# A change to a kernel

A Trainium2 kernel in Tile for eight cores. Each change is traced through the code before it is run; then its result is given, and at the end why.

## The inputs

From the reference program:

~~~python
D_MODEL = 1024
BATCH = 1
SEQ = 2048
DEPTH = 1
DEC_BATCH = 1
DEC_SEQ = 256
PAST_LEN = 128
HEAD_DIM = D_MODEL // 16
N_HEADS = 8
N_KV_HEADS = 2
GQA_GROUP = N_HEADS // N_KV_HEADS
WINDOW = 128
BLOCK = 128
N_FOURIER_GROUPS = 4
FOURIER_GROUP_WIDTH = D_MODEL // 16
N_MEM = 256
N_MEM_HEADS = 4
ATTN_WIDTH = N_HEADS * HEAD_DIM
KV_WIDTH = N_KV_HEADS * HEAD_DIM
FOURIER_WIDTH = N_FOURIER_GROUPS * FOURIER_GROUP_WIDTH
MEM_WIDTH = N_MEM_HEADS * HEAD_DIM
MIX_WIDTH = ATTN_WIDTH + FOURIER_WIDTH + MEM_WIDTH
IN_WIDTH = ATTN_WIDTH + 2 * KV_WIDTH + FOURIER_WIDTH + MEM_WIDTH
D_FF = 4 * D_MODEL
EPS = 1e-6
NEG_INF = -1e30
kernel_name = "hymba_style_window_gqa_fnet_memory_encoder"
_drawn_inputs = setup_float32
def setup_float32(seed: int = 0) -> dict:
    key = jax.random.key(0)
    ks = jax.random.split(key, 16)
    f32 = jnp.float32
    def gain(k, shape):
        return 1.0 + 0.02 * jax.random.normal(k, shape, f32)
    return {
        'x_prompt': jax.random.normal(ks[0], (BATCH, SEQ, D_MODEL), f32),
        'x_sample': jax.random.normal(ks[1], (DEC_BATCH, DEC_SEQ, D_MODEL), f32),
        'mem_prompt': jax.random.normal(ks[2], (BATCH, N_MEM, D_MODEL), f32),
        'mem_sample': jax.random.normal(ks[3], (DEC_BATCH, N_MEM, D_MODEL), f32),
        'g_mix': gain(ks[4], (DEPTH, D_MODEL)),
        'w_in': jax.random.normal(ks[5], (DEPTH, D_MODEL, IN_WIDTH), f32) * D_MODEL ** -0.5,
        'g_mem': gain(ks[6], (DEPTH, D_MODEL)),
        'w_mem_kv': jax.random.normal(ks[7], (DEPTH, D_MODEL, 2 * MEM_WIDTH), f32) * D_MODEL ** -0.5,
        'sinks': 0.5 * jax.random.normal(ks[8], (DEPTH, N_HEADS), f32),
        'g_grp': gain(ks[9], (DEPTH, MIX_WIDTH)),
        'w_out': jax.random.normal(ks[10], (DEPTH, MIX_WIDTH, D_MODEL), f32) * MIX_WIDTH ** -0.5,
        'g_ffn': gain(ks[11], (DEPTH, D_MODEL)),
        'w_ff1': jax.random.normal(ks[12], (DEPTH, D_MODEL, D_FF), f32) * D_MODEL ** -0.5,
        'w_ff2': jax.random.normal(ks[13], (DEPTH, D_FF, D_MODEL), f32) * D_FF ** -0.5,
        'g_final': gain(ks[14], (D_MODEL,)),
    }
def setup_float32(seed=0):
    import zlib
    import numpy as np
    out = dict(_drawn_inputs(seed))
    spreads = {}
    factors = {'g_mix': 2.911,
     'g_mem': 4.924,
     'sinks': 36.392,
     'g_grp': 3.672,
     'g_ffn': 3.72,
     'g_final': 8.228}
    for name, (base, spread) in spreads.items():
        noise = np.random.default_rng([zlib.crc32(name.encode()), seed]).standard_normal(out[name].shape)
        drawn = base * np.exp(spread * noise) if base else spread * noise
        out[name] = __import__('jax').numpy.asarray(drawn.astype(out[name].dtype))
    for name, factor in factors.items():
        out[name] = (out[name] * factor).astype(out[name].dtype)
    return out
def setup_inputs():
    return {k: jnp.asarray(v).astype(jnp.bfloat16) for k, v in setup_float32(0).items()}
~~~

## The kernel

This version passes the check below. Parts that the changes do not touch are left out, as marked.

~~~python
import numpy as np
import ml_dtypes
import concourse.bass as bass
from concourse import mybir
from concourse.masks import make_identity
BF = mybir.dt.bfloat16
F32 = mybir.dt.float32
AF = mybir.ActivationFunctionType
ALU = mybir.AluOpType
AX = mybir.AxisListType
NPBF = ml_dtypes.bfloat16
CORES = ("core_a", "core_b", "hbm")
EPS = 1e-6
NEG = -1e30
K = 1024
def input_shard_spec():
    return {
        "x_prompt": (None, CORES, None),
        "x_sample": (None, CORES, None),
        "mem_prompt": (None, CORES, None),
        "mem_sample": (None, CORES, None),
    }
def _tables():
    w = np.arange(64)
    n = np.arange(1024)
    dft = np.zeros((8, 128, 8, 2, 256), np.float32)
    for r in range(8):
        for par in range(2):
            k = 256 * r + 2 * np.arange(128) + par
            ang = 2 * np.pi * (np.outer(n, k) % 2048) / 2048.0
            cs = np.concatenate([np.cos(ang), np.sin(ang)], axis=1) / np.sqrt(2048.0)
            dft[r, :, :, par] = cs.reshape(8, 128, 256).transpose(1, 0, 2)
    dfts = np.zeros((8, 128, 2, 64), np.float32)
    ns = np.arange(256)
    for r in range(8):
        ang = 2 * np.pi * ((np.outer(ns, 32 * r + np.arange(32))) % 256) / 256.0
        cs = np.concatenate([np.cos(ang), np.sin(ang)], axis=1) / np.sqrt(256.0)
        dfts[r] = cs.reshape(2, 128, 64).transpose(1, 0, 2)
    angw = 2 * np.pi * (np.outer(w, w) % 64) / 64.0
    cw = np.zeros((128, 256), np.float32)
    for g in range(2):
        s = slice(64 * g, 64 * g + 64)
        cw[s, 64 * g:64 * g + 64] = np.cos(angw) / 8.0
        cw[s, 128 + 64 * g:128 + 64 * g + 64] = -np.sin(angw) / 8.0
    q = np.arange(128)[:, None]
    c = np.arange(128)[None, :]
    left = np.where(c >= q, -(q + 128.0 - c), NEG)
    cen = -np.abs(c - q).astype(np.float32)
    right = np.where(c <= q, -(128.0 + c - q), NEG)
    dist = np.zeros((8, 128, 5, 128), np.float32)
    for r in range(8):
        dist[r, :, 0] = left
        dist[r, :, 1] = left if r > 0 else NEG
        dist[r, :, 2] = cen
        dist[r, :, 3] = right
        dist[r, :, 4] = right if r < 7 else NEG
    bs = np.zeros((8, 128, 256), np.float32)
    for r in range(8):
        qi = 32 * r + np.arange(32)[:, None]
        ki = np.arange(256)[None, :]
        d = np.abs(ki - qi)
        bs[r] = np.tile(np.where(d <= 128, -d, NEG), (4, 1))
    stack = np.tile(np.eye(32, dtype=np.float32), (4, 1))
    misc = np.concatenate([cw, stack], axis=1)
    own = np.concatenate([dist.reshape(8, 128, 640), bs, dfts.reshape(8, 128, 128)], axis=2)
    f = lambda a: np.ascontiguousarray(a.astype(NPBF))
    return f(dft.reshape(8, 128, 4096)), f(own), f(misc)
class Lazy:
    def __init__(self, pool, tag, bufs, shape, dt, psum=False):
        self.pool, self.tag, self.bufs, self.shape, self.dt, self.psum = pool, tag, bufs, shape, dt, psum
        self.t = None
        self.uses = []
    def __call__(self):
        if self.t is None:
            self.t = self.pool.tile(list(self.shape), self.dt, name=self.tag, tag=self.tag, bufs=self.bufs)
        return self.t
class Sched:
    def __init__(self, t0):
        self.steps, self.writer, self.readers, self.t0 = [], {}, {}, t0
    def __call__(self, eng, fn, r=(), w=(), at=0.0, late=0):
        i = len(self.steps)
        deps = set()
        for k in r:
            if k in self.writer:
                deps.add(self.writer[k])
            if isinstance(k, Lazy) and k.psum:
                deps.update(self.readers.get(k, ()))
        for k in w:
            if k in self.writer:
                deps.add(self.writer[k])
            deps.update(self.readers.get(k, ()))
        for k in r:
            self.readers.setdefault(k, set()).add(i)
        for k in w:
            self.writer[k] = i
            self.readers[k] = set()
        tiles = {(k[0] if isinstance(k, tuple) else k) for k in (*r, *w)}
        tiles = [k for k in tiles if isinstance(k, Lazy)]
        for k in tiles:
            k.uses.append(i)
        self.steps.append((eng, fn, deps, tiles, at, i + late))
        return i
    def run(self):
        n = len(self.steps)
        end, start, who = [None] * n, [None] * n, [None] * n
        free = {}
        rings = {}
        todo = list(range(n))
        todo.sort(key=lambda i: self.steps[i][5])
        while todo:
            best = None
            for i in todo:
                eng, fn, deps, tiles, at, prio = self.steps[i]
                if any(end[d] is None for d in deps):
                    continue
                for e, dur in eng.items():
                    t = max(at, free.get(e, self.t0))
                    for d in deps:
                        t = max(t, end[d] + (0.0 if who[d] == e else 0.2))
                    ok = True
                    for k in tiles:
                        ring = rings.setdefault((k.pool, k.tag), [])
                        if k not in ring and len(ring) >= k.bufs:
                            old = ring[-k.bufs]
                            if any(end[u] is None for u in old.uses):
                                ok = False
                                break
                            t = max(t, max(end[u] for u in old.uses) + 0.2)
                    if not ok:
                        continue
                    key = (t, prio, t + dur)
                    if len(eng) > 1:
                        key = (t + 0.5 * dur - 0.5 * min(eng.values()), prio, t + dur)
                    if best is None or key < best[0]:
                        best = (key, i, e, t, dur)
            assert best is not None, "no step can go"
            _, i, e, t, dur = best
            start[i], end[i], who[i] = t, t + dur, e
            free[e] = t + dur
            for k in self.steps[i][3]:
                ring = rings[(k.pool, k.tag)]
                if k not in ring:
                    ring.append(k)
            todo.remove(i)
        self.end = max(end)
        for i in sorted(range(n), key=lambda i: (start[i], i)):
            self.steps[i][1](who[i])
def kernel(tc, ins, outs):
    nc = tc.nc
    t_dft, t_own, t_misc = _tables()
    d_dft = nc.inline_tensor(t_dft)
    d_own = nc.inline_tensor(t_own)
    d_misc = nc.inline_tensor(t_misc)
    pid = nc.partition_id()
    groups = [list(range(8))]
    x_p = ins["x_prompt"][0]
    x_s = ins["x_sample"][0]
    w_in = ins["w_in"][0].rearrange("(k p) n -> p k n", p=128)
    w_mem = ins["w_mem_kv"][0].rearrange("(k p) n -> p k n", p=128)
    w_out = ins["w_out"][0].rearrange("(k p) n -> p k n", p=128)
    w_ff1 = ins["w_ff1"][0].rearrange("(k p) n -> p k n", p=128)
    w_ff2 = ins["w_ff2"][0].rearrange("(k p) n -> p k n", p=128)
    from contextlib import ExitStack
    with ExitStack() as es:
        big = es.enter_context(tc.tile_pool(name="big", bufs=1))
        per = es.enter_context(tc.tile_pool(name="per", bufs=1))
        wk = es.enter_context(tc.tile_pool(name="wk", bufs=2))
        st = es.enter_context(tc.tile_pool(name="st", bufs=2))
        ps = es.enter_context(tc.tile_pool(name="ps", bufs=2, space=bass.MemoryType.PSUM))
        def bank(tag, name, shape=(128, 512), dt=F32):
            return ps.tile(list(shape), dt, name=name, tag=tag, bufs=2)
        es.enter_context(tc.manual_schedule())
        turn = [0]
        def any_bank(name, shape=(128, 512), dt=F32):
            turn[0] += 1
            return bank(("S", "T", "A", "F")[turn[0] % 4], name, shape, dt)
        def hold(load, after, why):
            tc.add_manual_dep(load.ins, after.ins.name,
                              mybir.DependencyInfo(mybir.DependencyClass.Sync, mybir.DependencyReason.DATA), reason=why)
        B = lambda kb: int(kb * 1024)
        wkvu = big.tile([128, 8, 512], BF, name="wkvu", offset=B(28))
        wqr = big.tile([128, 8, 512], BF, name="wqr", offset=B(36))
        wq = big.tile([128, 8, 512], BF, name="wq", offset=B(44))
        wqm = big.tile([128, 8, 256], BF, name="wqm", offset=B(52))
        wmm = big.tile([128, 8, 512], BF, name="wmm", offset=B(56))
        xm = big.tile([64, K], BF, name="xm", offset=B(64))
        identf = big.tile([128, 128], F32, name="identf", offset=B(66))
        onesf = big.tile([128, 128], F32, name="onesf", offset=B(66.5))
        diag = big.tile([128, 2, 128], F32, name="diag", offset=B(67))
        RB = big.tile([128, 352], F32, name="RB", offset=B(68))
        RBq = big.tile([128, 288], F32, name="RBq", offset=B(70))
        junk_s = big.tile([128, K], BF, name="junk_s", offset=B(72))
        junk_v = big.tile([128, K], BF, name="junk_v", offset=B(74))
        Ga = big.tile([128, 8, 512], BF, name="Ga", offset=B(80))
        Gb = big.tile([128, 8, 640], BF, name="Gb", offset=B(88))
        G2 = big.tile([128, 8, 256], BF, name="G2", offset=B(98))
        dft = big.tile([128, 8, 2, 256], BF, name="dft", offset=B(102))
        uE = big.tile([128, 2, 4, 512], BF, name="uE", offset=B(120))
        zero = big.tile([128, 512], BF, name="zero", offset=B(110))
        hT = big.tile([128, 8, 288], BF, name="hT", offset=B(144))
        Ma = big.tile([128, 512], BF, name="Ma", offset=B(148.5))
        Mb = big.tile([128, 640], BF, name="Mb", offset=B(149.5))
        M2 = big.tile([128, 256], BF, name="M2", offset=B(150.75))
        mT = big.tile([128, 8, 64], BF, name="mT", offset=B(151.25))
        xt = per.tile([128, 2, K], BF, name="xt")
        xs = per.tile([32, K], BF, name="xs")
        grm = per.tile([8, 128], BF, name="grm")
        grk = per.tile([8, 128], BF, name="grk")
        gro = per.tile([16, 128], BF, name="gro")
        misc = per.tile([128, 288], BF, name="misc")
        own = per.tile([128, 1024], BF, name="own")
# ... lines 212 to 214 left out
        sink = per.tile([128, 8], F32, name="sink")
        sinks_s = per.tile([128, 2], F32, name="sinks_s")
        eps_t = per.tile([128, 1], F32, name="eps_t")
        ssx = per.tile([128, 3], F32, name="ssx")
        gmix = per.tile([128, 8], F32, name="gmix")
        gmem = per.tile([128, 8], F32, name="gmem")
        gcol = per.tile([128, 16], F32, name="gcol")
        ident_t = per.tile([128, 128], BF, name="ident")
        ident = ident_t[:]
        rsx = per.tile([128, 3], F32, name="rsx")
        kx = per.tile([128, 512], BF, name="kx")
        vx = per.tile([128, 4, 128], BF, name="vx")
        nsink = per.tile([128, 8], F32, name="nsink")
        nsink_s = per.tile([128, 2], F32, name="nsink_s")
        qsc = per.tile([128, 4], F32, name="qsc")
        nslope = per.tile([128, 2], F32, name="nslope")
        nc.scalar.dma_start(out=xt[:, 0, :], in_=x_p[0:128, :])
        nc.scalar.preload_act_table_set("natural_log_exp_and_others")
        nc.scalar.dma_start(out=grk[:], in_=ins["g_mem"][0].rearrange("(k p) -> k p", p=128))
        nc.sync.dma_start(out=grm[:], in_=ins["g_mix"][0].rearrange("(k p) -> k p", p=128))
        nc.sync.dma_start(out=xt[:, 1, :], in_=x_p[128:256, :])
        nc.sync.dma_start(out=wkvu[:, 0:4], in_=w_in[:, 0:4, 512:1024])
        nc.sync.dma_start(out=xs[:], in_=x_s[:, :])
        nc.sync.dma_start(out=wkvu[:, 4:8], in_=w_in[:, 4:8, 512:1024])
        nc.sync.dma_start(out=xm[0:32, :], in_=ins["mem_prompt"][0])
        nc.sync.dma_start(out=xm[32:64, :], in_=ins["mem_sample"][0])
        nc.sync.dma_start(out=wmm[:], in_=w_mem)
        nc.sync.dma_start(out=wqr[:], in_=w_in[:, :, 0:512])
        make_identity(nc, ident)
        ccm = tc.collective(replica_groups=groups, shared_outs=[Ga[:], Gb[:], G2[:]], sems=3)
        cc = ccm.__enter__()
        nc.gpsimd.dma_start(out=own[:, 0:640], in_=d_own[bass.ds(pid, 1), :, 0:640].rearrange("o p f -> p (o f)"))
        make_identity(nc, identf[:])
        nc.gpsimd.memset(onesf[:], 1.0)
# ... lines 249 to 261 left out
        def warm(n, cols=512):
            wu = any_bank("wu")
            for _ in range(n):
                nc.tensor.matmul(wu[:, 0:cols], lhsT=zero[:, 0:128], rhs=zero[:, 0:cols], start=True, stop=True)
        warm(6)
        def rstd(dst, ssq, width, power=-0.5):
            rows, n = ssq.shape
            ln = st.tile([128, n], F32, name="ln", tag=f"ln{n}", bufs=4)
            nc.scalar.activation(ln[0:rows], ssq, AF.Ln, bias=eps_t[0:rows], scale=1.0 / width)
            nc.scalar.activation(dst, ln[0:rows], AF.Exp, scale=power)
        nc.scalar.activation(junk_s[:], xt[:, 0], AF.Square, accum_out=ssx[:, 0:1])
        gp = any_bank("gp", (128, 8), BF)
        nc.tensor.transpose(gp[:], grm[:], ident[0:8, 0:8])
        nc.vector.tensor_copy(gmix[:], gp[:])
        for b in range(2):
            for k0, k1 in ((0, 5), (5, 8)):
                tp = any_bank("tp", (128, k1 - k0, 128), BF)
                for k in range(k0, k1):
                    nc.tensor.transpose(tp[:, k - k0], xt[:, b, 128 * k:128 * k + 128], ident)
                dst = hT[:, :, 128 * b:128 * b + 128]
                if k0 == 0:
                    nc.vector.tensor_tensor(dst[:, 0:k1], tp[:], gmix[:, 0:k1].unsqueeze(2).broadcast_to([128, k1, 128]),
                                            ALU.mult)
                else:
                    for k in range(k0, k1):
                        nc.scalar.activation(dst[:, k], tp[:, k - k0], AF.Copy, scale=gmix[:, k:k + 1])
        tp = any_bank("tp", (128, 8, 32), BF)
        for k in range(8):
# ... lines 290 to 294 left out
        ssm = per.tile([64, 1], F32, name="ssm")
        rsm = per.tile([64, 1], F32, name="rsm")
# ... lines 297 to 301 left out
        for kh in range(2):
# ... lines 303 to 306 left out
            if kh == 1:
                for i in range(3):
                    rows = 32 if i == 2 else 128
                    dg = st.tile([32, 32], F32, name="diag_s", bufs=1)[:] if i == 2 else diag[:, i]
                    nc.vector.tensor_scalar_mul(dg, identf[0:rows, 0:rows], rsx[0:rows, i:i + 1])
# ... lines 312 to 329 left out
        qT = big.tile([128, 4, 288], BF, name="qT", offset=B(136))
        qmT = big.tile([128, 2, 288], BF, name="qmT", offset=B(138.5))
        qTs = big.tile([128, 4, 32], BF, name="qTs", offset=B(143.75))
        kvm = big.tile([128, 4, 2, 256], BF, name="kvm", offset=B(128))
        ksm = big.tile([128, 4, 256], BF, name="ksm", offset=B(132))
        vm = big.tile([128, 2, 2, 256], BF, name="vm", offset=B(134))
        smv = big.tile([128, 2, 384], BF, name="smv", offset=B(140))
        PQ = big.tile([128, 2, 2, 256], BF, name="PQ", offset=B(141.5))
        PQs = big.tile([128, 2, 64], BF, name="PQs", offset=B(143.5))
        hA = per.tile([128, 8, 128], BF, name="hA")
        hB = per.tile([128, 8, 160], BF, name="hB")
        hx = [hA[:], hB[:, :, 0:128], hB[:, :, 128:160]]
        x1 = [xt[:, 0], xt[:, 1], xs[:]]
        junk = wk.tile([128, K], BF, name="junk", bufs=1)
        rf = [per.tile([128, 1], F32, name=f"rf{t}") for t in range(3)]
        negms = [st.tile([128, 8], F32, name=f"negm{b}", bufs=1) for b in range(2)]
        lsums = [st.tile([128, 8], F32, name=f"lsum{b}", bufs=1) for b in range(2)]
        h1 = {}
        wf1, wf2, wod = [], [], {}
        i0 = cc.remote_dma_broadcast_einops(Ga[:], Ma[:], remote_sem=cc.sems[0], repeat="R p f -> S p R f")
        ib = cc.remote_dma_broadcast_einops(Gb[:], Mb[:], remote_sem=cc.sems[2], repeat="R p f -> S p R f")
        rstd(rsm[:], ssm[:], K)
        gp = any_bank("gp2", (128, 8), BF)
# ... lines 353 to 357 left out
        dgm = st.tile([64, 64], F32, name="diag_m", bufs=1)
# ... lines 359 to 368 left out
        nc.vector.tensor_tensor(M2[:].rearrange("p (t m) -> p t m", t=4), pm[:],
                                RB[:, 288:352].unsqueeze(1).broadcast_to([128, 4, 64]), ALU.mult)
        i1 = cc.remote_dma_broadcast_einops(G2[:], M2[:], remote_sem=cc.sems[1], repeat="R p f -> S p R f")
        d = nc.sync.dma_start(out=wqm[:], in_=w_in[:, :, 1024:1280])
        g = nc.gpsimd.tensor_copy(kx[:, 128:384], Ma[:, 256:512])
        nc.gpsimd.tensor_copy(vx[:, 1:3], Ma[:, 0:256].rearrange("p (b f) -> p b f", b=2))
        hold(d, g, "the broadcasts go first")
        nc.sync.dma_start(out=dft[:], in_=d_dft[bass.ds(pid, 1), :, :].rearrange("o p f -> p (o f)"))
        nc.sync.dma_start(out=own[:, 640:1024], in_=d_own[bass.ds(pid, 1), :, 640:1024].rearrange("o p f -> p (o f)"))
        for gi in range(4):
            nc.gpsimd.tensor_copy(sinks_s[32 * gi:32 * gi + 32, :], sink[32 * gi:32 * gi + 32, gi:gi + 5:4])
# ... lines 380 to 386 left out
        def q_proj(j):
            p = any_bank("pq", (128, 288))
            for k in range(8):
                nc.tensor.matmul(p[:], lhsT=wq[:, k, 128 * j:128 * j + 128], rhs=hT[:, k, :], start=(k == 0), stop=(k == 7))
            nc.vector.scalar_tensor_tensor(qT[:, j], p[:], qsc[:, j:j + 1], RBq[:], ALU.mult, ALU.mult)
# ... lines 392 to 395 left out
        q_proj(0)
        lslot = (pid + 7) % 8
        rslot = (pid + 1) % 8
        T_X = 26.2
        S = Sched(25.0)
        pe = lambda cols, n=1: {"PE": cols / 1900.0 + 0.002 * n}
        PSUM_TAGS = dict(S=2, T=2, A=2, F=2)
        def psum(tag, shape=(128, 512), dt=F32):
            return Lazy(ps, tag, PSUM_TAGS[tag], shape, dt, psum=True)
        def work(tag, bufs, shape, dt):
            return Lazy(wk, tag, bufs, shape, dt)
        def copier(dst, src):
            return lambda e: (nc.scalar.copy(dst(), src()) if e == "ACT" else nc.vector.tensor_copy(dst(), src()))
        def fl(dve, act):
            return {"DVE": dve, "ACT": act}
        S({"Pool": 0.1}, lambda e: cc.wait_inc(cc.sems[0], i0, acquire=[Ga[:]]), w=["Ga"], at=T_X)
        S({"Pool": 0.46}, lambda e: (
            nc.gpsimd.tensor_copy(kx[:, 0:128], Ga[:, bass.ds(lslot, 1), 384:512].rearrange("p o f -> p (o f)")),
            nc.gpsimd.tensor_copy(kx[:, 384:512], Ga[:, bass.ds(rslot, 1), 256:384].rearrange("p o f -> p (o f)"))),
          r=["Ga"], w=["kx"])
        S({"Pool": 0.46}, lambda e: (
            nc.gpsimd.tensor_copy(vx[:, 0, :], Ga[:, bass.ds(lslot, 1), 128:256].rearrange("p o f -> p (o f)")),
            nc.gpsimd.tensor_copy(vx[:, 3, :], Ga[:, bass.ds(rslot, 1), 0:128].rearrange("p o f -> p (o f)"))),
          r=["Ga"], w=["vx"])
        S({"Pool": 0.1}, lambda e: cc.wait_inc(cc.sems[2], ib, acquire=[Gb[:]]), w=["G"], at=T_X + 3.6)
        def rec_attn(b, hp):
            negm, l = negms[b], lsums[b]
            Ps = []
            for kv in range(2):
# ... lines 425 to 428 left out
                P = work("P", 4, (128, 384), BF)
                Ps.append(P)
                def f_s(e, Sp=Sp, rs=rs):
                    nc.tensor.matmul(Sp()[:], lhsT=qT[rs, hp, 128 * b:128 * b + 128],
                                     rhs=kx[rs, 128 * b:128 * b + 384], start=True, stop=True)
                def f_m(e, Sp=Sp, sc=sc, h=h):
                    bb = dist[:, 1:4, :] if b == 0 else dist[:, 0:5:2, :]
                    nc.vector.tensor_tensor_reduce(
                        sc()[:].rearrange("p (c k) -> p c k", c=3), Sp()[:].rearrange("p (c k) -> p c k", c=3), bb,
                        -(2.0 ** -(h + 1)), nsink[:, h:h + 1], ALU.add, ALU.min, negm[:, h:h + 1])
                def f_e(e, sc=sc, P=P, h=h):
                    nc.scalar.activation(P()[:], sc()[:], AF.Exp, bias=negm[:, h:h + 1], scale=-1.0,
                                         accum_out=l[:, h:h + 1])
# ... lines 442 to 447 left out
                def f_t(e, kv=kv):
                    for c in range(3):
                        nc.tensor.transpose(pt()[:, kv, c], Ps[kv]()[:, 128 * c:128 * c + 128], ident)
                S(pe(384, 3), f_t, r=[Ps[kv]], w=[(pt, kv)])
            S(fl(0.47, 0.69), copier(lambda: pT()[:], lambda: pt()[:]), r=[(pt, 0), (pt, 1)], w=[pT])
            def f_v(e):
                for kv in range(2):
                    h = 4 * kv + hp
                    for c in range(3):
                        nc.tensor.matmul(pos[b]()[:, h], lhsT=pT()[:, kv, c], rhs=vx[:, b + c, 64 * kv:64 * kv + 64],
                                         start=(c == 0), stop=(c == 2))
# ... lines 459 to 473 left out
        def rec_norm(t, key, src, o, wd):
            rows = 32 if t == 2 else 128
            ssq = Lazy(st, "ssy", 6, (128, 1), F32)
            ln = Lazy(st, "lny", 6, (128, 1), F32)
            r = Lazy(st, "rsy", 6, (128, 1), F32)
            def f(e):
                nc.scalar.activation(junk[0:rows, 0:wd], src(), AF.Square, accum_out=ssq()[0:rows])
                nc.scalar.activation(ln()[0:rows], ssq()[0:rows], AF.Ln, bias=eps_t[0:rows], scale=1.0 / wd)
                nc.scalar.activation(r()[0:rows], ln()[0:rows], AF.Exp, scale=-0.5)
            S({"ACT": 0.55 + wd / 1200.0}, f, r=[key], w=[ssq, ln, r])
            engs = {"DVE": 0.13 + wd / 1920.0}
            if not key.psum:
                engs["Pool"] = 0.15 + wd / 700.0
            S(engs, lambda e: (nc.gpsimd if e == "Pool" else nc.vector).tensor_scalar_mul(
                ybs[t]()[0:rows, o:o + wd], src(), r()[0:rows]), r=[key, r], w=[(ybs[t], o)])
        def rec_transposed(t, keys, src, gofs, tag, rounds):
            rows = 32 if t == 2 else 128
            for k0 in range(0, 8, 4):
                tp = psum(tag, (128, 4, rows), BF)
                def f_t(e, tp=tp, k0=k0):
                    for k in range(k0, k0 + 4):
                        nc.tensor.transpose(tp()[:, k - k0], src()[0:rows, 128 * k:128 * k + 128], ident[0:rows, 0:rows])
                def f_c(e, tp=tp, k0=k0):
                    if e == "DVE":
                        nc.vector.tensor_tensor(hx[t][:, k0:k0 + 4], tp()[:],
                                                gcol[:, gofs + k0:gofs + k0 + 4].unsqueeze(2)
                                                .broadcast_to([128, 4, rows]), ALU.mult)
                    else:
                        for k in range(k0, k0 + 4):
                            nc.scalar.activation(hx[t][:, k], tp()[:, k - k0], AF.Copy,
                                                 scale=gcol[:, gofs + k:gofs + k + 1])
                S(pe(4 * rows, 4), f_t, r=list(keys(k0)), w=[tp])
                S(fl(0.07 + 4 * rows / 960.0, 4 * (0.145 + rows / 1200.0)), f_c, r=[tp], w=[("hx", t, k0, rounds)])
        def rec_out(t):
            rec_transposed(t, lambda k0: [(ybs[t], 0)] if k0 == 0 else [(ybs[t], 512), (ybs[t], 768)], lambda: ybs[t]()[:],
                           0, "FTT"[t], 0)
            hk = [("hx", t, 0, 0), ("hx", t, 4, 0)]
            if t < 2:
                for n in range(2):
# ... lines 513 to 515 left out
                        def f(e, p=p, s=s, kq=kq):
                            for k in range(kq, kq + 2):
                                nc.tensor.matmul(p()[:], lhsT=hx[t][:, k], rhs=wod["wo"][:, k, s], start=(k == 0),
                                                 stop=(k == 7))
                        S(pe(1024, 2), f, r=hk + ["wo"], w=[(p, kq)])
                    S({"DVE": 0.61}, lambda e, p=p, s=s: nc.vector.tensor_add(x1[t][:, s], p()[:], x1[t][:, s]),
                      r=[(p, kq) for kq in range(0, 8, 2)], w=[("x1", t, n)])
            else:
                part = work("tokrow", 3, (128, K), BF)
                for n in range(2):
                    p = psum("S")
                    s = slice(512 * n, 512 * n + 512)
                    def f(e, p=p, s=s):
                        for k in range(8):
                            j = k % 4
                            nc.tensor.matmul(p()[32 * j:32 * j + 32, :], lhsT=hx[2][:, k], rhs=wod["wo"][:, k, s],
                                             start=(k < 4), stop=(k >= 4), tile_position=(0, 32 * j))
# ... lines 533 to 541 left out
        def rec_ffn_in(t):
            rec_transposed(t, lambda k0: [("x1", t, k0 // 4)] + [("hx", t, a, 0) for a in (0, 4)], lambda: x1[t], 8,
                           "FTT"[t], 1)
        def rec_mem(t):
            rows = 32 if t == 2 else 128
            cs = slice(128 * t, 128 * t + rows)
            s = 1 if t == 2 else 0
            negm = Lazy(st, "negmm", 3, (128, 4), F32)
            l = Lazy(st, "lsumm", 3, (128, 4), F32)
            P = work("Pm", 2, (128, 4, 256), BF)
# ... lines 552 to 556 left out
                def f_s(e, Sp=Sp, rs=rs):
                    for j in range(2):
                        nc.tensor.matmul(Sp()[:, j], lhsT=qmT[rs, j, cs], rhs=kvm[rs, j, s], start=True, stop=True)
                def f_m(e, Sp=Sp, r=r):
                    nc.vector.tensor_reduce(negm()[0:rows, 2 * r:2 * r + 2], Sp()[:], AX.X, ALU.max, negate=True)
                def f_e(e, Sp=Sp, r=r):
                    for j in range(2):
                        i = 2 * r + j
                        nc.scalar.activation(P()[0:rows, i], Sp()[:, j], AF.Exp, bias=negm()[0:rows, i:i + 1],
                                             accum_out=l()[0:rows, i:i + 1])
# ... lines 567 to 570 left out
                def f_t(e, r=r):
                    for i in (2 * r, 2 * r + 1):
                        for c in range(2):
                            nc.tensor.transpose(pt()[:, i, c], P()[0:rows, i, 128 * c:128 * c + 128],
                                                ident[0:rows, 0:rows])
# ... lines 576 to 580 left out
            def f_v(e):
                for i in range(4):
                    hd = 2 * (i % 2) + i // 2
                    for c in range(2):
                        nc.tensor.matmul(po()[:, hd], lhsT=pT()[:, i, c, 0:rows], rhs=vm[:, s, c, 64 * hd:64 * hd + 64],
                                         start=(c == 0), stop=(c == 1))
            S(pe(512, 8), f_v, r=[pT, ("vm", s)], w=[po])
            S({"DVE": 0.1}, lambda e: nc.vector.reciprocal(l()[0:rows], l()[0:rows]), r=[(l, 0), (l, 1)], w=[(l, 2)])
            def f_y(e):
                for par in range(2):
                    nc.vector.tensor_tensor(ym()[0:rows, par:4:2], po()[:, par:4:2],
                                            l()[0:rows, 2 * par:2 * par + 2].unsqueeze(2).broadcast_to([rows, 2, 64]),
                                            ALU.mult)
            S({"DVE": 0.42}, f_y, r=[po, (l, 2)], w=[ym])
            rec_norm(t, ym, lambda: ym()[0:rows].rearrange("p h d -> p (h d)"), 768, 256)
        def rec_mem_values(s):
            tp = psum("T", (128, 2, 2, 128), BF)
            def f(e):
                for t in range(2):
                    for c in range(2):
                        nc.tensor.transpose(tp()[:, c, t], kvm[:, 2 + t, s, 128 * c:128 * c + 128], ident)
            S(pe(512, 4), f, r=[("kvm", s)], w=[tp])
            S(fl(0.34, 0.48), copier(lambda: vm[:, s].rearrange("p c (t f) -> p c t f", t=2), lambda: tp()[:]),
              r=[tp], w=[("vm", s)])
# ... lines 605 to 608 left out
                    def f(e, par=par, half=half):
                        for R in (2 * half, 2 * half + 1):
                            for b in range(2):
                                nc.tensor.matmul(p()[:, par], lhsT=uE[:, par, R, 256 * b + 128 * c:256 * b + 128 * c + 128],
                                                 rhs=dft[:, 2 * R + b, par], start=(R + b == 0), stop=(R == 3 and b == 1))
# ... lines 614 to 617 left out
        def rec_width(t):
            rows = 32 if t == 2 else 128
            p = psum("A" if t == 2 else "F", (rows, 256))
            def f(e):
                for c in range(2):
                    if t == 2:
                        lc, ls = PQs[:, c, 0:32], PQs[:, c, 32:64]
                    else:
                        lc, ls = PQ[:, c, 0, 128 * t:128 * t + 128], PQ[:, c, 1, 128 * t:128 * t + 128]
                    nc.tensor.matmul(p()[:, 128 * c:128 * c + 128], lhsT=lc, rhs=misc[:, 0:128], start=True, stop=False)
                    nc.tensor.matmul(p()[:, 128 * c:128 * c + 128], lhsT=ls, rhs=misc[:, 128:256], start=False, stop=True)
            S(pe(512, 4), f, r=["PQs"] if t == 2 else [("PQ", 0), ("PQ", 1)], w=[p])
            rec_norm(t, p, lambda: p()[:], 512, 256)
        def rec_sample_values():
            tp = psum("T", (128, 2, 3, 128), BF)
            def f(e):
                for i in range(3):
                    for c in range(2):
                        nc.tensor.transpose(tp()[:, c, i], ksm[:, 1 + i, 128 * c:128 * c + 128], ident)
# ... lines 637 to 640 left out
            def f(e):
                for c in range(2):
                    for n in range(2):
                        nc.tensor.matmul(p()[:, c], lhsT=smv[:, n, 128 + 128 * c:256 + 128 * c], rhs=dfts[:, n],
                                         start=(n == 0), stop=(n == 1))
            S(pe(256, 4), f, r=["smv", "own2"], w=[p])
            S(fl(0.2, 0.2), copier(lambda: PQs[:], lambda: p()[:]), r=[p], w=["PQs"])
        def rec_attn_sample():
# ... lines 649 to 651 left out
            es = Lazy(st, "es2", 1, (128, 2), F32)
            Ps = []
            for kv in range(2):
                rs = slice(64 * kv, 64 * kv + 64)
                Sp = psum("S", (128, 256))
                sc = work("sc", 3, (128, 384), F32)
                P = work("P", 4, (128, 384), BF)
                Ps.append(P)
                S(pe(256), lambda e, Sp=Sp, rs=rs: nc.tensor.matmul(
                    Sp()[:], lhsT=qTs[rs].rearrange("p j n -> p (j n)"), rhs=ksm[rs, 0, :], start=True, stop=True),
                  r=["ksm", "qTs"], w=[Sp])
                S({"DVE": 0.46}, lambda e, Sp=Sp, sc=sc, kv=kv: nc.vector.tensor_tensor_reduce(
                    sc()[:, 0:256], Sp()[:], bsm, nslope[:, kv:kv + 1], nsink_s[:, kv:kv + 1], ALU.add, ALU.min,
                    negm()[:, kv:kv + 1]), r=[Sp, "own2"], w=[sc, (negm, kv)])
                S({"ACT": 0.5}, lambda e, sc=sc, P=P, kv=kv: nc.scalar.activation(
                    P()[:, 0:256], sc()[:, 0:256], AF.Exp, bias=negm()[:, kv:kv + 1], scale=-1.0,
                    accum_out=l()[:, kv:kv + 1]), r=[sc, (negm, kv)], w=[P, (l, kv)])
            S({"DVE": 0.1}, lambda e: nc.vector.tensor_add(es()[:], negm()[:], sinks_s[:]),
              r=[(negm, 0), (negm, 1)], w=[es])
            S({"ACT": 0.1}, lambda e: nc.scalar.activation(es()[:], es()[:], AF.Exp), w=[es])
            S({"DVE": 0.35}, lambda e: (nc.vector.tensor_add(l()[:], l()[:], es()[:]),
                                        nc.vector.reciprocal(l()[:], l()[:])), r=[es, (l, 0), (l, 1)], w=[(l, 2)])
            pt = psum("T", (128, 2, 2, 128), BF)
            pT = work("pTs", 1, (128, 2, 2, 128), BF)
            for kv in range(2):
                S({"DVE": 0.2}, lambda e, kv=kv: nc.vector.tensor_scalar_mul(Ps[kv]()[:, 0:256], Ps[kv]()[:, 0:256],
                                                                            l()[:, kv:kv + 1]), r=[(l, 2)], w=[Ps[kv]])
                def f_t(e, kv=kv):
                    for c in range(2):
                        nc.tensor.transpose(pt()[:, kv, c], Ps[kv]()[:, 128 * c:128 * c + 128], ident)
                S(pe(256, 2), f_t, r=[Ps[kv]], w=[(pt, kv)])
            S(fl(0.34, 0.48), copier(lambda: pT()[:], lambda: pt()[:]), r=[(pt, 0), (pt, 1)], w=[pT])
            def f_v(e):
                for kv in range(2):
                    for g in range(4):
                        for c in range(2):
                            nc.tensor.matmul(po()[:, 4 * kv + g], lhsT=pT()[:, kv, c, 32 * g:32 * g + 32],
                                             rhs=smv[:, c, 64 * kv:64 * kv + 64], start=(c == 0), stop=(c == 1))
            S(pe(1024, 16), f_v, r=[pT, "smv"], w=[po])
            rec_norm(2, po, lambda: po()[:].rearrange("p h d -> p (h d)"), 0, 512)
        def rec_ff1(hin, hkeys, f0, m, dst, n):
            p = psum("F", (128, m, n))
            r = work("rl", 2, (128, 512), F32)
            rv = lambda: r()[:, 0:m * n].rearrange("p (m n) -> p m n", m=m)
            for i in range(m):
                ff = f0 + i
                def f(e, i=i, ff=ff):
                    for k in range(8):
                        nc.tensor.matmul(p()[:, i], lhsT=wf1[ff // 4][:, k, 128 * (ff % 4):128 * (ff % 4) + 128],
                                         rhs=hin[:, k], start=(k == 0), stop=(k == 7))
                S(pe(8 * n, 8), f, r=hkeys + [("wf1", ff // 4)], w=[(p, i)])
            S({"ACT": 0.06 + m * n / 1200.0}, lambda e: nc.scalar.activation(rv(), p()[:], AF.Relu),
              r=[(p, i) for i in range(m)], w=[r])
            S({"DVE": 0.07 + m * n / 960.0}, lambda e: nc.vector.tensor_tensor(h1[dst][:, f0:f0 + m, :], rv(), rv(),
                                                                              ALU.mult), r=[r], w=[(dst, f0)])
        pos = [psum("A", (128, 8, 64)) for _ in range(2)]
        def arrive(key, at, fn=None):
            S({key if isinstance(key, str) else "c%d" % key[1]: 0.0}, (lambda e: fn()) if fn else (lambda e: None), w=[key], at=at)
        arrive("wqm", 32.9)
        arrive("dft", 36.1)
        arrive("own2", 36.5)
        def rec_q(j):
            p = psum("F", (128, 288))
            def f(e):
                for k in range(8):
                    nc.tensor.matmul(p()[:], lhsT=wq[:, k, 128 * j:128 * j + 128], rhs=hT[:, k, :],
                                     start=(k == 0), stop=(k == 7))
            S(pe(2304, 8), f, w=[p])
            S({"DVE": 0.44}, lambda e: nc.vector.scalar_tensor_tensor(qT[:, j], p()[:], qsc[:, j:j + 1], RBq[:],
                                                                      ALU.mult, ALU.mult), r=[p], w=[("qT", j)])
        def rec_qm(j):
            p = psum("F", (128, 288))
            def f(e):
                for k in range(8):
                    nc.tensor.matmul(p()[:], lhsT=wqm[:, k, 128 * j:128 * j + 128], rhs=hT[:, k, :],
                                     start=(k == 0), stop=(k == 7))
            S(pe(2304, 8), f, r=["wqm"], w=[p])
            S({"DVE": 0.37}, lambda e: nc.vector.tensor_tensor(qmT[:, j], p()[:], RBq[:], ALU.mult), r=[p], w=["qmT%d" % j])
        S({"Pool": 0.1}, lambda e: (cc.wait_inc(cc.sems[1], i1, acquire=[G2[:]]), ccm.__exit__(None, None, None)),
          r=["G"], w=["G2"], at=T_X + 5.1)
        def load_ff1(c):
            wf1.append(big.tile([128, 8, 512], BF, name=f"wf1_{c}", offset=B(8 * c)))
            nc.sync.dma_start(out=wf1[c][:], in_=w_ff1[:, :, 512 * c:512 * c + 512])
        def loads(e):
            wod["wo"] = big.tile([128, 8, K], BF, name="wo", offset=B(64))
            nc.sync.dma_start(out=wod["wo"][:], in_=w_out)
            for c in range(2, 8):
                load_ff1(c)
        G2v = G2[:].rearrange("p r (t s m) -> p t s r m", t=4, s=2)
        Gu = Gb[:, :, 0:512].rearrange("p r (b f) -> p r b f", b=2)
        uEv = uE[:].rearrange("p a r (b f) -> p a r b f", b=2)
        def rec_u(par, b):
            S({"Pool": 2.0}, lambda e: nc.gpsimd.tensor_tensor(uEv[:, par, :, b], Gu[:, 0:4, b], Gu[:, 4:8, b],
                                                              ALU.subtract if par else ALU.add),
              r=["G"], w=[("uE", par)])
        S({"SP": 4.0}, lambda e: (load_ff1(0), load_ff1(1)), w=[("wf1", 0), ("wf1", 1)], at=36.5)
        def rec_loads():
            S({"SP": 7.0}, loads, r=["qmT0", "qmT1", "own2", ("wf1", 0)], w=["wo"], at=41.0)
            for c in range(2, 8):
                S({"SP": 3.2}, lambda e: None, r=["wo"], w=[("wf1", c)])
        def rec_kvm(s_):
            S({"ACT": 0.95, "Pool": 1.4}, lambda e: (nc.scalar.copy if e == "ACT" else nc.gpsimd.tensor_copy)(
                kvm[:, :, s_].rearrange("p t (r m) -> p t r m", r=8), G2v[:, :, s_]), r=["G2"], w=[("kvm", s_)])
        def rec_ksm():
            S({"Pool": 1.34}, lambda e: [nc.gpsimd.tensor_copy(ksm[:, i].rearrange("p (r m) -> p r m", r=8),
                                                              Gb[:, :, 512 + 32 * i:544 + 32 * i]) for i in range(4)],
              r=["G"], w=["ksm"])
            S({"ACT": 0.2}, lambda e: nc.scalar.copy(qTs[:], qT[:, :, 256:288]), r=[("qT", j) for j in range(4)],
              w=["qTs"])
        rec_q(1)
        rec_attn(0, 0)
        rec_q(2)
        rec_attn(0, 1)
        rec_q(3)
        rec_attn(0, 2)
        rec_attn(0, 3)
        rec_kvm(0)
        rec_close(0)
        rec_qm(0)
        rec_qm(1)
        rec_loads()
        for par in range(2):
            for b in range(2):
                rec_u(par, b)
        rec_attn(1, 0)
        rec_mem_values(0)
        rec_mem(0)
        rec_attn(1, 1)
        rec_fourier(0)
        rec_fourier(1)
        rec_width(0)
        rec_width(1)
        rec_attn(1, 2)
        rec_attn(1, 3)
        rec_out(0)
        rec_ffn_in(0)
        rec_close(1)
        rec_mem(1)
        rec_ksm()
        rec_kvm(1)
        rec_out(1)
        rec_ffn_in(1)
        rec_sample_values()
        rec_mem_values(1)
        rec_attn_sample()
        rec_mem(2)
        rec_width(2)
        rec_out(2)
        rec_ffn_in(2)
        def mk_h1a(e):
            h1["A"] = big.tile([128, 32, 128], BF, name="h1a", offset=B(144))
        S({"x": 0.0}, mk_h1a, r=["qmT0", "qmT1", "kx", "vx"], w=["h1a"])
        hkA = [("hx", 0, 0, 1), ("hx", 0, 4, 1), "h1a"]
        hkB = [("hx", t, a, 1) for t in (1, 2) for a in (0, 4)] + ["h1b"]
        def mk_h1b(e):
            h1["B"] = big.tile([128, 32, 160], BF, name="h1b", offset=B(64))
        S({"x": 0.0}, mk_h1b, r=[("x1", t, n) for t in range(3) for n in range(2)], w=["h1b"])
        fb = 0
        for c in range(8):
            rec_ff1(hA, hkA, 4 * c, 4, "A", 128)
        while fb < 32:
            m = min(3, 32 - fb)
            rec_ff1(hB, hkB, fb, m, "B", 160)
            fb += m
        S.run()
        print("estimate", S.end)
        h1a, h1b = h1["A"], h1["B"]
        h1v = [h1a, h1b[:, :, 0:128], h1b[:, :, 128:160]]
        for c in range(8):
            wf2.append(big.tile([128, 4, K], BF, name=f"wf2_{c}", offset=B(136 - 8 * c)))
            nc.sync.dma_start(out=wf2[c][:], in_=w_ff2[:, 4 * c:4 * c + 4, :])
        gfin = big.tile([128, K], BF, name="gfin", offset=B(54))
        nc.sync.dma_start(out=gfin[:], in_=ins["g_final"].rearrange("(o n) -> o n", o=1).broadcast_to([128, K]))
        def ffn_rstd(t):
            rows = 32 if t == 2 else 128
            ssq = st.tile([128, 1], F32, name="ssf", bufs=2)
            nc.scalar.activation(junk[0:rows], x1[t], AF.Square, accum_out=ssq[0:rows])
            rstd(rf[t][0:rows], ssq[0:rows], K, -1.0)
        def col_tiled(lf, rf, nk):
            part = wk.tile([128, K], BF, name="tokrow", tag="tokrow", bufs=3)
            q = []
            for n in range(2):
                p = bank("S", "pct")
                for kk in range(0, nk, 4):
                    for j in range(4):
                        nc.tensor.matmul(p[32 * j:32 * j + 32, :], lhsT=lf(kk + j),
                                         rhs=rf(kk + j, n), start=(kk == 0), stop=(kk == nk - 4),
                                         tile_position=(0, 32 * j))
                s = slice(512 * n, 512 * n + 512)
                if n:
                    nc.scalar.copy(part[:, s], p[:])
                else:
                    nc.vector.tensor_copy(part[:, s], p[:])
            for n in range(2):
                s = slice(512 * n, 512 * n + 512)
                u = bank("T", "pst", (32, 512))
                nc.tensor.matmul(u[:], lhsT=misc[:, 256:288], rhs=part[:, s], start=True, stop=True)
                q.append(u[:])
            return q
        def token_rows(tag, lf, rf, nk, done):
            for n in range(2):
                p = bank(tag, "ptk")
                for k in range(nk):
                    nc.tensor.matmul(p[:], lhsT=lf(k), rhs=rf(k, n), start=(k == 0), stop=(k == nk - 1))
                done(n, p[:])
        def final(t):
            rows = 32 if t == 2 else 128
            sq = st.tile([128, 2], F32, name="sq", bufs=2)
            x2 = big.tile([128, K], F32, name=f"x2_{t}", offset=B(56))
            def half(n, q):
                s = slice(512 * n, 512 * n + 512)
                nc.vector.scalar_tensor_tensor(x2[0:rows, s], q, rf[t][0:rows], x1[t][:, s], ALU.mult, ALU.add)
                nc.scalar.activation(junk[0:rows, s], x2[0:rows, s], AF.Square, accum_out=sq[0:rows, n:n + 1])
                nc.vector.tensor_tensor(x2[0:rows, s], x2[0:rows, s], gfin[0:rows, s], ALU.mult)
            def close():
                ss = st.tile([128, 1], F32, name="ssfin", bufs=2)
                r = st.tile([128, 1], F32, name="rfin", bufs=2)
                nc.vector.tensor_add(ss[0:rows], sq[0:rows, 0:1], sq[0:rows, 1:2])
                rstd(r[0:rows], ss[0:rows], K)
                ob = big.tile([128, K], BF, name=f"ob{t}", offset=B(48 + 2 * t))
                nc.vector.tensor_scalar_mul(ob[0:rows, 0:640], x2[0:rows, 0:640], r[0:rows])
                nc.scalar.activation(ob[0:rows, 640:K], x2[0:rows, 640:K], AF.Copy, scale=r[0:rows])
                rv = big.tile([rows, 8, K], BF, name=f"recv{t}", offset=B(16 * t))
                with tc.collective(replica_groups=groups, shared_outs=[rv[:]], sems=1) as cc:
                    inc = cc.remote_dma_broadcast_einops(rv[:], ob[0:rows], remote_sem=cc.sems[0],
                                                         repeat="R p f -> S p R f")
                    cc.wait_inc(cc.sems[0], inc, acquire=[rv[:]])
                if t < 2:
                    dst = outs[0][0].rearrange("(r b p) f -> b p r f", b=2, p=128)[t]
                else:
                    dst = outs[1][0].rearrange("(r p) f -> p r f", p=32)
                nc.sync.dma_start(out=dst, in_=rv[:])
            return half, close
        def ff2(t):
            lf = lambda k: h1v[t][:, k, :]
            rw = lambda k, n: wf2[k // 4][:, k % 4, 512 * n:512 * n + 512]
            half, close = final(t)
            if t == 2:
                for n, q in enumerate(col_tiled(lf, rw, 32)):
                    half(n, q)
            else:
                token_rows("FA"[t], lf, rw, 32, half)
            close()
        for t in range(3):
            ffn_rstd(t)
        for t in range(3):
            ff2(t)
~~~

## The check

Each version is built for the chip and then run in the instruction-level simulator with its race detector on. The run must end, and the outputs must be finite and agree with the reference within bounds. A version can fail by a data race, a semaphore race, a deadlock, NaN or inf, wrong values, a read of memory that it has not written, or a refusal by the build. The simulator fills memory that was never written with NaN and refuses most reads of bytes that still belong to an earlier tile. Tile gives a tile its slot at its first write; tiles of one tag take their slots in the order in which the code first writes them, while other ready work may be reordered; a deadlock over slots is found when the kernel is built.

## Change 1, to the kernel above

~~~diff
--- before.py
+++ after.py
@@ -2,6 +2,7 @@
 import ml_dtypes
 import concourse.bass as bass
 from concourse import mybir
+from concourse.replica_groups import PhysicalAddress, get_dma_mask_from_physical, logical_to_physical_core_id
 from concourse.masks import make_identity
 BF = mybir.dt.bfloat16
 F32 = mybir.dt.float32
@@ -814,7 +815,6 @@
             rec_ff1(hB, hkB, fb, m, "B", 160)
             fb += m
         S.run()
-        print("estimate", S.end)
         h1a, h1b = h1["A"], h1["B"]
         h1v = [h1a, h1b[:, :, 0:128], h1b[:, :, 128:160]]
         for c in range(8):
@@ -871,16 +871,28 @@
                 ob = big.tile([128, K], BF, name=f"ob{t}", offset=B(48 + 2 * t))
                 nc.vector.tensor_scalar_mul(ob[0:rows, 0:640], x2[0:rows, 0:640], r[0:rows])
                 nc.scalar.activation(ob[0:rows, 640:K], x2[0:rows, 640:K], AF.Copy, scale=r[0:rows])
-                rv = big.tile([rows, 8, K], BF, name=f"recv{t}", offset=B(16 * t))
-                with tc.collective(replica_groups=groups, shared_outs=[rv[:]], sems=1) as cc:
-                    inc = cc.remote_dma_broadcast_einops(rv[:], ob[0:rows], remote_sem=cc.sems[0],
-                                                         repeat="R p f -> S p R f")
-                    cc.wait_inc(cc.sems[0], inc, acquire=[rv[:]])
+                rv, sem = recv[t], oc.sems[t]
                 if t < 2:
                     dst = outs[0][0].rearrange("(r b p) f -> b p r f", b=2, p=128)[t]
                 else:
                     dst = outs[1][0].rearrange("(r p) f -> p r f", p=32)
-                nc.sync.dma_start(out=dst, in_=rv[:])
+                nc.sync.dma_start(out=dst[:, 0], in_=ob[0:rows])
+                for arm in tc.SwitchCoreId([mybir.EngineType.Pool, mybir.EngineType.SP]):
+                    r = arm.logical % 8
+                    if r:
+                        to = logical_to_physical_core_id(arm.logical - r, arm.node_id_4)
+                        peer = PhysicalAddress.from_phys(to, node_id=arm.node_id_4)
+                        oc.remote_dma(rv[:, r], ob[0:rows], remote_sem=sem, pid=peer.pnc, routing_id=peer.rid,
+                                      dma_engine_mask=get_dma_mask_from_physical(arm.pa.phys, to))
+                    else:
+                        if t == 0:
+                            oc.wait_entry_barrier(synchronizes=[])
+                        n = 0
+                        for q in range(1, 8):
+                            other = logical_to_physical_core_id(arm.logical + q, arm.node_id_4)
+                            n += get_dma_mask_from_physical(other, arm.pa.phys).bit_count()
+                        oc.wait_inc(sem, n, acquire=[rv[:]])
+                        nc.sync.dma_start(out=dst[:, 1:8], in_=rv[:, 1:8])
             return half, close
         def ff2(t):
             lf = lambda k: h1v[t][:, k, :]
@@ -894,5 +906,7 @@
             close()
         for t in range(3):
             ffn_rstd(t)
-        for t in range(3):
-            ff2(t)
+        recv = [big.tile([128 if t < 2 else 32, 8, K], BF, name=f"recv{t}", offset=B(16 * t)) for t in range(3)]
+        with tc.collective(replica_groups=groups, shared_outs=[x[:] for x in recv], sems=3) as oc:
+            for t in range(3):
+                ff2(t)
~~~

### Trace

1. The hunks, in order.
   - Imports: `PhysicalAddress`, `get_dma_mask_from_physical` and `logical_to_physical_core_id` are added.
   - After `S.run()`, a Python `print` goes.
   - In `close()`, the per-tile `rv`, its one-semaphore collective, the broadcast, the wait and the full store go. In their place come `rv, sem = recv[t], oc.sems[t]`, a store of `ob` to `dst[:, 0]`, and a per-core switch on Pool and SP. The switch sends `ob` to one core, or waits and stores `dst[:, 1:8]`.
   - At the end, three `recv` tiles are made at 0, 16 and 32 KiB, inside one collective with `sems=3` round the three `ff2` calls.

2. Imports and print. The three new names are used only in the switch. `S.end` has no other printed use after the run. Nothing on the chip changes here.

3. Name binding in `close()`. `recv` and `oc` are read when `close()` runs, which is inside `ff2(t)`, after both are bound at kernel level. The line `r = arm.logical % 8` rebinds the name that held the `rfin` tile. The last uses of that tile are `tensor_scalar_mul(... r[0:rows])` and `activation(... scale=r[0:rows])`, both above the switch, and `final(t)` gives each call its own scope. `n` is local to `close()`, while `half` has its own `n`. No stale name is read.

4. Bytes of the receive tiles. One row is 8 * 1024 * 2 = 16384 bytes. So `recv0` covers 0 to 16 KiB, `recv1` 16 to 32, and `recv2` 32 to 48 on 32 partitions. The `ob` tiles lie at 48, 50 and 52 KiB, `gfin` at 54 to 56 and `x2` at 56 to 60. `h1b` starts at 64 and takes 32 * 160 * 2 = 10240 bytes. `wf2_7` starts at 80, and `wf2_0` ends at 144, where `h1a` starts. None of these overlaps a receive tile. The former `recv{t}` had the same offsets, so the footprint is equal.

5. Earlier tenants of those bytes. `wf1_0` to `wf1_5` hold 0 to 48 KiB and are read by the `rec_ff1` matmuls. All of those are emitted by `S.run()`, before `recv` is created. Does making all three tiles before `ff2(0)` wait on something that comes later? The readers of `wf1` are only `rec_ff1` steps, and `ff2` reads `h1v` and `wf2`. So the release of `wf1` needs no instruction inside the new collective, and no cycle forms. The cost is that entry readiness waits for the whole first feed-forward layer, which `ff2` needs anyway.

6. Can a remote write reach a core whose `wf1` reads are unfinished? The collective names all three tiles in `shared_outs`, and its entry precedes every send. Only the first core of the group receives; its own ready signal depends on the release of the old tenants. Senders call `oc.remote_dma(...)` with no explicit barrier call, while the receiver calls `oc.wait_entry_barrier(synchronizes=[])` once, at t=0. The earlier code also sends through a collective method with no explicit barrier call, so an entry wait inside the send call fits the printed usage. The receiver never sends, which explains its explicit call. How the builder records that wait across arms is not printed, so this remains a small risk rather than a finding.

7. The sends. Take logical core 1: `r` is 1, `to` is the physical number of logical core 0, and `rv[:, 1]` on the peer receives `ob`. For core 4 the slot is 4, and for core 7 it is 7. Core 0 has `r` = 0 and takes the other branch. Slots 1 to 7 are each written once, by different cores, with no overlap. Shapes agree: `rv[:, r]` is [128, 1024] and `ob[0:rows]` is [128, 1024]. At t=2 both are [32, 1024].

8. Semaphore count. A send from core `arm.logical` uses `get_dma_mask_from_physical(arm.pa.phys, to)`. The receiver sums `get_dma_mask_from_physical(other, arm.pa.phys).bit_count()` for q = 1 to 7, with `other` at logical + q. Source and target stand in the same argument order on both sides, so each sender's mask is the one counted. The Trainium skill's DMA page says each participating engine's last descriptor makes a strongly ordered increment after its data, so a count of mask bits over seven senders is the full total if remote sends post one per engine. That page warns that two DMAs sharing a semaphore can fill a partial count. Here seven share `oc.sems[t]`, but the wait is for the sum of all of them, so no partial total meets it. Does a t=1 send count toward t=0? It raises `oc.sems[1]`, a different semaphore, and `sems=3` covers t = 0, 1, 2.

9. The final store. On core 0, `oc.wait_inc(sem, n, acquire=[rv[:]])` precedes `nc.sync.dma_start(out=dst[:, 1:8], in_=rv[:, 1:8])`. The wait acquires the tile that SP then reads, so the dependency is tracked as in the removed form. Slot 0 of `rv` is never written; is it ever read? The store reads 1:8 only, and `dst[:, 0]` comes from `ob` directly. No unwritten byte leaves the tile. The two DRAM ranges are disjoint: with t < 2, `dst` is p r f, r = 0 against r = 1 to 7; t=2 likewise.

10. Readers of `ob`. It has two now: the SP store and the Pool remote send. Both only read, and each `ob{t}` has its own 2 KiB, never rewritten. The collective's closing exit follows all three `ff2` calls. `x2_t` shares 56 to 60 KiB across t as before; its last readers are the two engine scalings, on engines outside the switch.

11. Order on the queues and the hang question. Core 0's Pool blocks in `wait_inc` at t=0. Does any sender need core 0 to go on? Of core 0, senders need only its ready signal, given at entry, before any wait. At t=1 core 0's PE, VectorE and ScalarE go on unless they need Pool, and printed `half` and `token_rows` have no Pool work. No circular wait is seen. SP on core 0 blocks on its store, but `wf2` and `gfin` loads were issued before the collective.

12. What the other cores produce. Core 3 writes its own rows into `dst[:, 0]` of its own output, and nothing into 1:8. Formerly every core stored the full result. Is that a wrong output? The kernel prints only an input shard spec; `dst` spans all eight blocks in one tensor. Core 0 holds the complete and correctly placed result: block 0 from itself, block r from core r. If every core's copy were compared, cores 1 to 7 would fail, with unwritten rows. The printed lines do not settle which copy is read. The design, with the receiver chosen as logical % 8 == 0, makes sense only when the first core's copy counts.

13. Weighing. Shapes, slots, bytes, masks and counts agree on every trip. The riskiest new access is the remote write into `rv[:, r]` over the old `wf1` bytes, closed by the collective's `shared_outs` entry and by `oc.wait_inc(sem, n, acquire=[rv[:]])` before the read. The main remaining doubts are whether copies on other cores are compared, and the barrier's bookkeeping across arms. The forecast is a pass, with moderate confidence.

Verdict before the run: it passes the check (chance of passing: 66 in 100).

### Result

The version passed the check.

## Why change 1 passed

A near version read memory that it had not written, or went out of bounds:

~~~text
concourse.bass_interp.WorkerFailure: Worker process crashed during simulation: 3 (exit code 1), 4 (exit code 1), 5 (exit code 1), 6 (exit code 1), 7 (exit code 1), 8 (exit code 1)
Worker 3 raised RuntimeError: Attempt to read data for sbuf tensor recv0_1848 (id: 220) accessed memory that's potentially conflicting with
- wf1_0_624 (line 734, id: 97)
- wf1_1_626 (line 734, id: 98)
~~~

From that version to this one:

~~~diff
--- before.py
+++ after.py
@@ -873,10 +873,15 @@
                 nc.scalar.activation(ob[0:rows, 640:K], x2[0:rows, 640:K], AF.Copy, scale=r[0:rows])
                 rv, sem = recv[t], oc.sems[t]
-                for arm in tc.SwitchCoreId([mybir.EngineType.Pool]):
+                if t < 2:
+                    dst = outs[0][0].rearrange("(r b p) f -> b p r f", b=2, p=128)[t]
+                else:
+                    dst = outs[1][0].rearrange("(r p) f -> p r f", p=32)
+                nc.sync.dma_start(out=dst[:, 0], in_=ob[0:rows])
+                for arm in tc.SwitchCoreId([mybir.EngineType.Pool, mybir.EngineType.SP]):
                     r = arm.logical % 8
                     if r:
                         to = logical_to_physical_core_id(arm.logical - r, arm.node_id_4)
-                        dst = PhysicalAddress.from_phys(to, node_id=arm.node_id_4)
-                        oc.remote_dma(rv[:, r], ob[0:rows], remote_sem=sem, pid=dst.pnc, routing_id=dst.rid,
+                        peer = PhysicalAddress.from_phys(to, node_id=arm.node_id_4)
+                        oc.remote_dma(rv[:, r], ob[0:rows], remote_sem=sem, pid=peer.pnc, routing_id=peer.rid,
                                       dma_engine_mask=get_dma_mask_from_physical(arm.pa.phys, to))
                     else:
@@ -888,10 +893,5 @@
                             n += get_dma_mask_from_physical(other, arm.pa.phys).bit_count()
                         oc.wait_inc(sem, n, acquire=[rv[:]])
-                if t < 2:
-                    dst = outs[0][0].rearrange("(r b p) f -> b p r f", b=2, p=128)[t]
-                else:
-                    dst = outs[1][0].rearrange("(r p) f -> p r f", p=32)
-                nc.sync.dma_start(out=dst[:, 0], in_=ob[0:rows])
-                nc.sync.dma_start(out=dst[:, 1:8], in_=rv[:, 1:8])
+                        nc.sync.dma_start(out=dst[:, 1:8], in_=rv[:, 1:8])
             return half, close
         def ff2(t):
~~~

The easiest place to break was the read of `rv[:, 1:8]`. Only the core with `arm.logical % 8 == 0` receives data. The other seven push one slot each and get nothing in their own `recv` tiles, whose 0 to 48 KiB last held `wf1` chunks.

The line that keeps it right is the store inside the `else:` arm, `nc.sync.dma_start(out=dst[:, 1:8], in_=rv[:, 1:8])`, with SP added to the switch. It directly follows `oc.wait_inc(sem, n, acquire=[rv[:]])`. That call holds no engine by itself; it makes this core's later accesses of `rv` wait for the count, so the store runs only where the bytes arrive and after they do.

In the near version the same store stood after the switch, so every core ran it. The message has worker 3 reading `recv0` and meeting `wf1_0` and `wf1_1`: `recv0` at 0 to 16 KiB covers exactly those two 8 KiB chunks, never overwritten on a sending core. The store is the only printed local read of `recv0`. The deciding rule, that bytes of an earlier tile may not be read, comes from the message and the check's text.

The pass also shows the check accepts seven cores that store only `dst[:, 0]`.

On a chip. No chip run of this version is shown, and a pass in the simulator leaves that open.

The trace in hindsight. Step 9 decided it, with the store behind the acquire, though it did not say that the other cores must skip that store; step 12 noted that they write nothing into 1:8, but only as a doubt about the outputs, not as what keeps the read safe.

Step 11 is false: "Core 0's Pool blocks in `wait_inc` at t=0". The call only declares the count; the store that reads `rv` waits.

Step 5 is false: "entry readiness waits for the whole first feed-forward layer, which `ff2` needs anyway". `recv` lies over `wf1_0` to `wf1_5` only, not all eight chunks.

Step 10's "Readers of `ob`. It has two now" fails on core 0, which has only the store.

Step 1 is wrong to have the `recv` tiles made "inside one collective": the line that makes them stands just before the `with tc.collective(...)` that names them.

Step 6 left the barrier's bookkeeping across arms as a guess, and step 12 left the compared copy open; the pass settles both for the simulator.

To carry over. When an exchange becomes a gather to one core, check that every local read of bytes of the receive buffer that the senders have not written themselves sits in the receiver's arm behind its acquire, because on the senders those bytes are unwritten or still belong to an earlier tile.
